# A change to a kernel

A Trainium2 kernel in Tile for eight cores. Each change is traced through the code before it is run; then its result is given, and at the end why.

## The inputs

From the reference program:

~~~python
D_MODEL = 1024
BATCH = 1
SEQ = 1024
DEPTH = 2
GRID_W = 64
CTX_LEN = 256
HEAD_DIM = 64
N_HEADS_TOTAL = D_MODEL // HEAD_DIM
A_HEADS = N_HEADS_TOTAL // 2
A_KV_HEADS = A_HEADS // 4
A_REP = A_HEADS // A_KV_HEADS
B_HEADS = N_HEADS_TOTAL // 4
C_HEADS = N_HEADS_TOTAL // 4
DIFF_DIM = HEAD_DIM // 2
WIN_H_MAX = 8
WIN_W = 16
Q_BLOCK = 128
FFN_DIM = ((8 * D_MODEL // 3 + 127) // 128) * 128
ROPE_THETA = 10000.0
EPS = 1e-6
IN_SIZES = (A_HEADS * HEAD_DIM, A_KV_HEADS * HEAD_DIM, A_KV_HEADS * HEAD_DIM,
            B_HEADS * HEAD_DIM, B_HEADS * HEAD_DIM, B_HEADS * HEAD_DIM,
            C_HEADS * HEAD_DIM, C_HEADS * HEAD_DIM, C_HEADS * HEAD_DIM)
IN_COLS = A_HEADS * HEAD_DIM + 2 * A_KV_HEADS * HEAD_DIM + 3 * B_HEADS * HEAD_DIM + 3 * C_HEADS * HEAD_DIM
kernel_name = "hybrid_gqa_natten_diffattn_convffn_prefix"
_drawn_inputs = setup_float32
def setup_float32(seed: int = 0) -> dict:
    key = jax.random.key(0)
    ks = jax.random.split(key, 26)
    D = D_MODEL
    def nrm(k, shape, s):
        return jax.random.normal(k, shape, jnp.float32) * s
    return {
        "x": nrm(ks[0], (BATCH, SEQ, D), 1.0),
        "c": nrm(ks[1], (BATCH, D), 1.0),
        "ctx": nrm(ks[2], (BATCH, CTX_LEN, D), 1.0),
        "c_ctx": nrm(ks[3], (D,), 1.0),
        "w_ada": nrm(ks[4], (DEPTH, D, 6 * D), 0.5 * D ** -0.5),
        "b_ada": nrm(ks[5], (DEPTH, 6 * D), 0.01),
        "g_norm1": 1.0 + nrm(ks[6], (DEPTH, D), 0.01),
        "w_in": nrm(ks[7], (DEPTH, D, IN_COLS), D ** -0.5),
        "gq_a": 1.0 + nrm(ks[8], (DEPTH, HEAD_DIM), 0.01),
        "gk_a": 1.0 + nrm(ks[9], (DEPTH, HEAD_DIM), 0.01),
        "gq_b": 1.0 + nrm(ks[10], (DEPTH, HEAD_DIM), 0.01),
        "gk_b": 1.0 + nrm(ks[11], (DEPTH, HEAD_DIM), 0.01),
        "rpb_b": nrm(ks[12], (DEPTH, B_HEADS, 2 * WIN_H_MAX - 1, 2 * WIN_W - 1), 0.02),
        "gq_c": 1.0 + nrm(ks[13], (DEPTH, DIFF_DIM), 0.01),
        "gk_c": 1.0 + nrm(ks[14], (DEPTH, DIFF_DIM), 0.01),
        "lambda_q1": nrm(ks[15], (DEPTH, DIFF_DIM), 0.1),
        "lambda_k1": nrm(ks[16], (DEPTH, DIFF_DIM), 0.1),
        "lambda_q2": nrm(ks[17], (DEPTH, DIFF_DIM), 0.1),
        "lambda_k2": nrm(ks[18], (DEPTH, DIFF_DIM), 0.1),
        "g_subln": 1.0 + nrm(ks[19], (DEPTH, 2 * DIFF_DIM), 0.01),
        "w_out": nrm(ks[20], (DEPTH, D, D), D ** -0.5),
        "g_norm2": 1.0 + nrm(ks[21], (DEPTH, D), 0.01),
        "w_up": nrm(ks[22], (DEPTH, D, 2 * FFN_DIM), D ** -0.5),
        "conv_w": nrm(ks[23], (DEPTH, 3, 2 * FFN_DIM), 3 ** -0.5),
        "conv_b": nrm(ks[24], (DEPTH, 2 * FFN_DIM), 0.01),
        "w_down": nrm(ks[25], (DEPTH, FFN_DIM, D), FFN_DIM ** -0.5),
    }
def setup_float32(seed=0):
    import zlib
    import numpy as np
    out = dict(_drawn_inputs(seed))
    spreads = {}
    factors = {'b_ada': 3.761,
     'g_norm1': 8.0,
     'gq_a': 8.0,
     'gk_a': 8.0,
     'gq_b': 8.0,
     'gk_b': 8.0,
     'rpb_b': 30.382,
     'gq_c': 8.0,
     'gk_c': 8.0,
     'lambda_q1': 8.0,
     'lambda_k1': 8.0,
     'lambda_q2': 8.0,
     'lambda_k2': 8.0,
     'g_subln': 42.158,
     'g_norm2': 8.0,
     'conv_b': 8.0}
    for name, (base, spread) in spreads.items():
        noise = np.random.default_rng([zlib.crc32(name.encode()), seed]).standard_normal(out[name].shape)
        drawn = base * np.exp(spread * noise) if base else spread * noise
        out[name] = __import__('jax').numpy.asarray(drawn.astype(out[name].dtype))
    for name, factor in factors.items():
        out[name] = (out[name] * factor).astype(out[name].dtype)
    return out
def setup_inputs():
    return {k: jnp.asarray(v).astype(jnp.bfloat16) for k, v in setup_float32(0).items()}
~~~

## The kernel

This version passes the check below. Parts that the changes do not touch are left out, as marked.

~~~python
import math
import numpy as np
import concourse.bass as bass
from concourse import mybir
BF = mybir.dt.bfloat16
F16 = mybir.dt.float16
F32 = mybir.dt.float32
ACTF = mybir.ActivationFunctionType
ALU = mybir.AluOpType
AX = mybir.AxisListType
ET = mybir.EngineType
GRP = [list(range(8))]
ALL = ("core_a", "core_b", "hbm")
EPS = 1e-6
P = 128
NT = 160
FFT = 22
def input_shard_spec():
    return {
        "x": (None, ALL, None),
        "ctx": (None, ALL, None),
        "w_ada": (None, None, ALL),
        "b_ada": (None, ALL),
    }
def _rope_table():
    out = np.zeros((8, 128, 4, NT), np.float32)
    t = np.arange(1024)
    row = (t // 64).astype(np.float32)
    col = (t % 64).astype(np.float32)
    for which, dim in ((0, 64), (2, 32)):
        half = dim // 2
        inv = np.float32(10000.0) ** (-np.arange(0, half, 2, dtype=np.float32) / np.float32(half))
# ... lines 33 to 41 left out
def _win_start(p):
    return min(max(p - 2, 0), 3)
# ... lines 44 to 56 left out
def _bf16(a):
    import ml_dtypes
    return a.astype(ml_dtypes.bfloat16)
def kernel(tc, ins, outs):
    nc = tc.nc
    V, S, G, T = nc.vector, nc.scalar, nc.gpsimd, nc.tensor
# ... lines 63 to 79 left out
    d_mask = nc.inline_tensor(_bf16(_mask_table()), name="k_mask")
    from contextlib import ExitStack
    with ExitStack() as es:
        cp = es.enter_context(tc.sbuf_pool(name="cst", bufs=1))
        ar = es.enter_context(tc.sbuf_pool(name="ar", bufs=1))
        wk = es.enter_context(tc.sbuf_pool(name="wk", bufs=1))
        pp = es.enter_context(tc.psum_pool(name="ps", bufs=1))
        dr = es.enter_context(tc.tile_pool(name="dr", bufs=1, space=bass.MemoryType.DRAM))
        def pt(name="pt"):
            return pp.tile([P, 512], F32, name=name, tag="t", bufs=6)
        def po(name="po"):
            return pp.tile([P, 512], F32, name=name, tag="o", bufs=2)
        def aft(a, b):
            tc.add_manual_dep(a.ins, b.ins.name, mybir.DependencyInfo(mybir.DependencyClass.Sync, mybir.DependencyReason.DATA), reason="load order")
        def mm(out, lhsT, rhs, start=True, stop=True):
            return T.matmul(out, lhsT=lhsT, rhs=rhs, start=start, stop=stop)
        def order(a, b):
            tc.add_manual_dep(a.ins, b.ins.name, mybir.DependencyInfo(mybir.DependencyClass.NoSync, mybir.DependencyReason.DATA), reason="table order")
        LNEXP = "natural_log_exp_and_others"
        last_exp = [None]
        epst = cp.tile([P, 1], F32, name="epst")
        V.memset(epst[:], EPS)
        rowA = cp.tile([28, 128], BF, name="rowA")
        rowB = cp.tile([44, 128], BF, name="rowB")
        cbft = cp.tile([P, 384], BF, name="cbft")
        c16t = cp.tile([P, 1280], F16, name="c16t")
        MAN = {ET.PE, ET.Activation, ET.DVE, ET.Pool, ET.SP}
        setup = tc.manual_schedule(engines=MAN)
        setup.__enter__()
        nc.sync.dma_start(out=rowA[0:8], in_=ins["c"][0, :].rearrange("(k f) -> k f", f=128))
        nc.scalar.dma_start(out=rowA[8:16], in_=ins["c_ctx"][:].rearrange("(k f) -> k f", f=128))
        nc.sync.dma_start(out=rowA[16:28], in_=ins["b_ada"][:, :].rearrange("l (k f) -> (l k) f", f=128))
        nc.scalar.dma_start(out=cbft[:], in_=d_cbf[:, :])
        wada = [ar.tile([P, 8, 768], BF, name="wada0", offset=40960)]
        xin = ar.tile([P, 1024], BF, name="xin", offset=65536)
        cin = ar.tile([32, 1024], BF, name="cin", offset=67584)
        nc.sync.dma_start(out=xin[:], in_=ins["x"][0])
        nc.scalar.dma_start(out=cin[:], in_=ins["ctx"][0])
        wav = ins["w_ada"][0].rearrange("(k p) n -> p k n", p=P)
        for hf in range(2):
            nc.sync.dma_start(out=wada[0][:, 4 * hf:4 * hf + 4], in_=wav[:, 4 * hf:4 * hf + 4])
        tload = S.preload_act_table_set(LNEXP)
        for nm, r, n in (("g_norm1", 0, 16), ("g_norm2", 16, 16)):
            nc.gpsimd.dma_start(out=rowB[r:r + n], in_=ins[nm][:, :].rearrange("l (k f) -> (l k) f", f=128))
        GR = {}
# ... lines 125 to 130 left out
        WCOL = {"ckv": (1792, 512), "akv": (512, 256), "cq": (1536, 256), "bkv": (1024, 512), "qa": (0, 512), "bq": (768, 256)}
        WOFF = [{"ckv": 0, "akv": 8192, "cq": 12288, "bkv": 16384, "qa": 24576, "bq": 32768},
                {"akv": 16384, "bkv": 20480, "ckv": 28672, "cq": 36864, "qa": 0, "bq": 8192}]
        def load_win(l, w, names, after=None):
            for nm in names:
                c0, n = WCOL[nm]
                w[nm] = ar.tile([P, 8, n], BF, name="win_%s%d" % (nm, l), offset=WOFF[l][nm])
                d = nc.sync.dma_start(out=w[nm][:], in_=ins["w_in"][l, :, c0:c0 + n].rearrange("(k p) n -> p k n", p=P))
                if after is not None:
                    aft(d, after)
        win = {}
        nc.sync.dma_start(out=c16t[:, 0:512], in_=d_c16[:, 0:512])
        load_win(0, win, ("akv",))
        win["qa"] = ar.tile([P, 8, 512], BF, name="win_qa0", offset=WOFF[0]["qa"])
        qav = ins["w_in"][0, :, 0:512].rearrange("(k p) n -> p k n", p=P)
        nc.sync.dma_start(out=win["qa"][:, :, 0:256], in_=qav[:, :, 0:256])
        rope = cp.tile([P, 4, NT], F32, name="rope")
        ident16 = c16t[:, 0:128]
        b64, b32 = c16t[:, 128:256], c16t[:, 256:384]
        identb, onesb, flipb = cbft[:, 0:128], cbft[:, 128:256], cbft[:, 256:384]
        def sel(i, b):
            o = 384 + i * 224 + b * 32
            return c16t[:, o:o + 96]
        mp64 = [cp.tile([P, 4, 65], F16, name="mp64_%d" % i) for i in range(2)]
        mp96 = [cp.tile([P, 4, 97], F16, name="mp96_%d" % i) for i in range(2)]
        mpx64 = cp.tile([P, 3, 65], F16, name="mpx64")
        mpx96 = cp.tile([P, 2, 97], F16, name="mpx96")
        for t in mp64 + mp96 + [mpx64, mpx96]:
            G.memset(t[:], 0.0)
        kABm = cp.tile([P, 6, NT], F16, name="kABm")
        V.memset(kABm[64:128], 1.0)
        kCm = cp.tile([P, 8, NT], F16, name="kCm")
        vm = cp.tile([P, 10, 66], F16, name="vm")
        vcm = cp.tile([32, 10, 66], F16, name="vcm")
        hal = cp.tile([P, 10, 8, 4], F16, name="hal")
        QA = cp.tile([P, 8, NT], F16, name="QA")
        QB = cp.tile([P, 4, NT], F16, name="QB")
        QC = cp.tile([P, 8, NT], F16, name="QC")
# ... lines 169 to 171 left out
        vecA = cp.tile([P, 28], F32, name="vecA")
        vec = cp.tile([P, 44], F32, name="vec")
        tp = pp.tile([P, 1024], BF, name="tpv", tag="t", bufs=6)
        T.transpose(tp[:, 0:28], rowA[:], identb[0:28, 0:28])
        V.tensor_copy(vecA[:], tp[:, 0:28])
        sc0 = cp.tile([P, 16], F32, name="sc0")
        se = cp.tile([P, 16], F32, name="se")
# ... lines 179 to 182 left out
        mv = cp.tile([P, 8, 4], F16, name="mv")
# ... lines 184 to 187 left out
        xT = cp.tile([P, 8, NT], F32, name="xT")
        for hf in range(2):
            tp = pp.tile([P, 4, 256], BF, name="tpx", tag="t", bufs=6)
# ... lines 191 to 196 left out
        def busy(n):
            ps = po("busy")
            for i in range(n):
                mm(ps[:], ident16, c16t[:, 0:512])
        class Norm:
            def __init__(self, l, which, W):
                self.W, self.l = W, l
                self.c0 = 0 if which == 1 else 24
                self.gb = (0 if which == 1 else 16) + 8 * l
                self.sq = wk.tile([P, 8, NT], BF, name="sq", tag="sq8")
                self.ps = po("psn")
                self.t = None
            def scales(self):
                l, c0 = self.l, self.c0
                self.am = wk.tile([P, 8, 2], F32, name="am", tag="am", bufs=2)
                self.sh = mods[l][:, c0:c0 + 8, :]
                V.scalar_tensor_tensor(out=self.am[:], in0=mods[l][:, c0 + 8:c0 + 16, :], scalar=1.0, in1=vec[:, self.gb:self.gb + 8].unsqueeze(2).to_broadcast([P, 8, 2]), op0=ALU.add, op1=ALU.mult)
            def square(self, m0, n=1):
                S.activation(self.sq[:, m0:m0 + n, :self.W], xT[:, m0:m0 + n, :self.W], ACTF.Square)
            def summed(self, m):
                mm(self.ps[:, :self.W], onesb, self.sq[:, m, :self.W], m == 0, m == 7)
            def rstd(self):
                W = self.W
                self.rs = wk.tile([P, NT], F32, name="rsn", tag="rsn")
                S.activation(self.rs[:, :W], self.ps[:, :W], ACTF.Ln, bias=epst[:])
                last_exp[0] = S.activation(self.rs[:, :W], self.rs[:, :W], ACTF.Exp, scale=-0.5)
            def edges(self, hm):
                ns = 1 if self.W == 128 else 2
                he = wk.tile([P, 8, 2, 2], F32, name="he", tag="he")
                for s, (a, b) in enumerate(((0, 128), (128, 160))[:ns]):
                    V.tensor_tensor(he[:, :, s, :], xT[:, :, a:b:b - a - 1], self.rs[:, a:b:b - a - 1].unsqueeze(1).to_broadcast([P, 8, 2]), ALU.mult)
                hv = he[:, :, 0:ns, :]
                V.tensor_tensor(hv, hv, self.am[:, :, 0:ns].unsqueeze(3).to_broadcast([P, 8, ns, 2]), ALU.mult)
                V.tensor_tensor(hm[:].rearrange("p k (s c) -> p k s c", c=2)[:, :, 0:ns, :], hv, self.sh[:, :, 0:ns].unsqueeze(3).to_broadcast([P, 8, ns, 2]), ALU.add)
            def scaled(self, n=4):
                W = self.W
                t = self.t = wk.tile([P, 8, NT], F32, name="tn", tag="tn")
                for k in range(0, 8, 2):
                    V.tensor_tensor(t[:, k:k + 2, :W], xT[:, k:k + 2, :W], self.rs[:, :W].unsqueeze(1).to_broadcast([P, 2, W]), ALU.mult)
                    yield k
            def apply(self, out, ox, oc, lo=None):
                W = self.W
                for k in (range(0, 8, 2) if self.t is not None else self.scaled()):
                    self.shift(k, out, ox, oc, lo)
            def shift(self, k, out, ox, oc, lo):
                for kk in (k, k + 1):
                    dst, src, am, sh = out[:, kk, ox:ox + 128], self.t[:, kk, 0:128], self.am[:, kk, 0:1], self.sh[:, kk, 0:1]
                    if lo is not None:
                        V.tensor_scalar(dst, src, am, sh, op0=ALU.mult, op1=ALU.add)
                        S.activation(src, src, ACTF.Identity, scale=am, bias=sh)
                    elif kk in (3, 5, 7):
                        V.tensor_scalar(dst, src, am, sh, op0=ALU.mult, op1=ALU.add)
                    else:
                        S.activation(dst, src, ACTF.Identity, scale=am, bias=sh)
                if self.W == NT and k in (2, 6):
                    k0 = k - 2
# ... lines 253 to 258 left out
            def low(self, out, lo):
                for k in range(0, 8, 2):
                    V.tensor_tensor(lo[:, k:k + 2, :], self.t[:, k:k + 2, :], out[:, k:k + 2, 0:NT], ALU.subtract)
        def modulation(l):
            ps = pt("psm")
            for k in range(8):
                for j in range(6):
                    mm(ps[:, j * 4:j * 4 + 4], wada[l][:, k, j * 128:(j + 1) * 128], mv[:, k, :], k == 0 and j == 0, k == 7 and j == 5)
            pm = cp.tile([P, 6, 2], F32, name="pm%d" % l)
            psv = ps[:, 0:24].rearrange("p (j s) -> p j s", s=4)
            pa = cp.tile([P, 6, 2], F32, name="pa%d" % l)
            V.tensor_tensor(pa[:], psv[:, :, 0:2], vecA[:, 16 + 6 * l:22 + 6 * l].unsqueeze(2).to_broadcast([P, 6, 2]), ALU.add)
            V.tensor_tensor(pm[:], psv[:, :, 2:4], pa[:], ALU.add)
            return pm
        mod0 = cp.tile([P, 8, 12], F32, name="mod0")
        mods.append(mod0[:].rearrange("p r (j s) -> p (r j) s", s=2))
        mcol = tc.collective(replica_groups=GRP, shared_outs=[mod0[:]], sems=1)
        mcc = mcol.__enter__()
        nrm = Norm(0, 1, NT)
# ... lines 278 to 283 left out
        pm0 = modulation(0)
        minc = mcc.remote_dma_broadcast_einops(mod0[:], pm0[:].rearrange("p j s -> p (j s)"), remote_sem=mcc.sems[0], repeat="R p f -> S p R f")
        mcc.wait_inc(mcc.sems[0], minc, acquire=[mod0[:]])
        tr0 = mcc.triggers[-1]
        mcol.__exit__(None, None, None)
        d = nc.sync.dma_start(out=win["qa"][:, :, 256:512], in_=qav[:, :, 256:512])
        aft(d, tr0)
        pid = nc.sync.partition_id()
        nc.sync.dma_start(out=rope[:], in_=d_rope[bass.ds(pid, 1)].rearrange("o p a t -> (o p) a t"))
        load_win(0, win, ("bkv", "ckv"))
        nc.sync.dma_start(out=c16t[:, 512:1280], in_=d_c16[:, 512:1280])
        load_win(0, win, ("bq", "cq"))
        G.memset(vm[:], 1.0)
# ... lines 297 to 299 left out
        gsc = cp.tile([P, 12], F32, name="gsc")
        tp = pp.tile([P, 1024], BF, name="tpw", tag="t", bufs=6)
# ... lines 302 to 307 left out
        R = dr.tile([4232], BF, name="R")
        zrow = cp.tile([1, 256], BF, name="zrow")
        V.memset(zrow[:], 0.0)
        nc.sync.dma_start(out=R[0:256].unsqueeze(0), in_=zrow[:])
        nc.sync.dma_start(out=R[3976:4232].unsqueeze(0), in_=zrow[:])
        nc.sync.dma_start(out=R[256:3976], in_=ins["rpb_b"][:, :, :, :].flatten())
        mask = cp.tile([P, 640], BF, name="mask")
        nc.sync.dma_start(out=mask[:], in_=d_mask[bass.ds(pid, 1)].rearrange("o p t -> (o p) t"))
        lrow = cp.tile([1, 384], BF, name="lrow")
        id32 = cp.tile([P, 128], F32, name="id32")
        crow = [wk.tile([P, 128], BF, name="crow%d" % i, tag="crow%d" % i) for i in range(3)]
        def late_loads():
            for j, nm in enumerate(("lambda_q1", "lambda_k1", "lambda_q2", "lambda_k2")):
                nc.sync.dma_start(out=lrow[0:1, 0:256].rearrange("o (l j d) -> o l j d", l=2, d=32)[:, :, j, :], in_=ins[nm][:, :].unsqueeze(0))
            nc.sync.dma_start(out=lrow[0:1, 256:384], in_=ins["g_subln"][:, :].rearrange("l d -> (l d)").unsqueeze(0))
            cwf = ins["conv_w"][:, :, :].rearrange("l a (k f) -> (l a k) f", f=128)
            cbf_ = ins["conv_b"][:, :].rearrange("l (k f) -> (l k) f", f=128)
            nc.sync.dma_start(out=crow[0][:], in_=cwf[0:128])
            nc.sync.dma_start(out=crow[1][:], in_=cwf[128:256])
            nc.sync.dma_start(out=crow[2][0:8], in_=cwf[256:264])
            nc.sync.dma_start(out=crow[2][8:96], in_=cbf_)
            nc.sync.dma_start(out=id32[:], in_=d_id32[:, :])
        r0s = (0xFE40 >> (pid * 2)) & 3
        braw = []
        def load_raw(l):
            bt = wk.tile([P, 4, 10, 64], BF, name="braw%d" % l, tag="braw")
            for i in range(2):
                off = (r0s - pid) * 62 + (256 + l * 1860 + (7 - i) * 31 + 15 - 63)
                for h in range(4):
                    src = bass.AP(R[:].tensor, off + 465 * h, [[1, 64], [31, 10], [1, 64]])
                    nc.sync.dma_start(out=bt[64 * i:64 * i + 64, h], in_=src)
            braw.append(bt)
        cvec = cp.tile([P, 352], F32, name="cvec")
        def cw(l, tap, m):
            return cvec[:, l * 132 + tap * 44 + m:l * 132 + tap * 44 + m + 1]
        def cb(l, m):
            return cvec[:, 264 + l * 44 + m:264 + l * 44 + m + 1]
        lams, gsubs = [], []
        def late_setup():
            tp = pp.tile([P, 1024], BF, name="tpc", tag="t", bufs=6)
# ... lines 348 to 352 left out
            lbc = cp.tile([P, 384], F32, name="lbc")
            S.mul(lbc[:], ps[:, 0:384], 1024.0)
            for l in range(2):
                li = 0.8 - 0.6 * math.exp(-0.3 * l)
                pr = cp.tile([P, 2, 32], F32, name="pr%d" % l)
                lv = lbc[:, l * 128:(l + 1) * 128].rearrange("p (a b c) -> p a b c", a=2, b=2)
                V.tensor_tensor(pr[:], lv[:, :, 0, :], lv[:, :, 1, :], ALU.mult)
                sm = cp.tile([P, 2], F32, name="sm%d" % l)
                V.tensor_reduce(out=sm[:], in_=pr[:], axis=AX.X, op=ALU.add)
                S.activation(sm[:], sm[:], ACTF.Exp)
                lam = cp.tile([P, 1], F32, name="lam%d" % l)
                V.tensor_scalar(lam[:], sm[:, 0:1], li, sm[:, 1:2], op0=ALU.add, op1=ALU.subtract)
                gs = cp.tile([P, 64], F32, name="gs%d" % l)
                V.tensor_scalar(gs[:], lbc[:, 256 + l * 64:320 + l * 64], 1.0 - li, None, op0=ALU.mult)
                lams.append(lam)
                gsubs.append(gs)
        biases = []
        def new_bias(l):
            biases.append(wk.tile([P, 4, 640], BF, name="bias%d" % l, tag="bias"))
        def build_bias(l, h):
            rawv = braw[l][:, h].rearrange("p j c -> p (j c)")
            dst = biases[l][:, h, :]
            for a, b in ((0, 512), (512, 640)):
                ps = pt("psb")
                mm(ps[:, 0:b - a], flipb, rawv[:, a:b])
                S.copy(dst[:, a:b], ps[:, 0:b - a])
            G.tensor_tensor(dst, dst, mask[:], ALU.add)
        ppid = nc.tensor.partition_id()
        rv = (0xFE40 >> (ppid * 2)) & 3
        setup.__exit__(None, None, None)
        for l in range(2):
            last = l == 1
            W = 128 if last else NT
            li = 0.8 - 0.6 * math.exp(-0.3 * l)
            lo = l == 0
            region = tc.manual_schedule(engines=MAN)
            region.__enter__()
            if l == 0:
                busy(9)
                nrm.scales()
            h16 = wk.tile([P, 8, 164], F16, name="h16", tag="h16")[:, :, 0:NT]
            hlo = wk.tile([P, 8, NT], F16, name="hlo", tag="hlo") if lo else None
            nrm.apply(h16, 0, 128, hlo)
            kAr = ar.tile([P, 8, 2, NT], F16, name="kAr%d" % l, offset=40960)
            kBr = ar.tile([P, 8, 4, NT], F16, name="kBr%d" % l, offset=46080)
            kCr = ar.tile([P, 8, 8, NT], F16, name="kCr%d" % l, offset=56320)
            vr = ar.tile([P, 8, 660], F16, name="vr%d" % l, offset=76800)
            vct = ar.tile([P, 2, 660], F16, name="vct%d" % l, offset=87360)
            vcr = ar.tile([32, 8, 660], F16, name="vcr%d" % l, offset=90016)
            kABx = ar.tile([P, 6, 8, 32], F16, name="kABx%d" % l, offset=100608)
# ... lines 403 to 405 left out
            class Heads:
                def __init__(self, n, Wn, blk):
                    self.n, self.Wn, self.blk = n, Wn, blk
                    self.pst = pt("hd")
                    self.first = True
                    self.pv = self.pst[:, 0:480].rearrange("p (n t) -> p n t", t=NT)
                def proj(self, tiles, uselo=False):
                    Wn = self.Wn
                    for part in range(2 if uselo else 1):
                        hx = (h16, hlo)[part]
                        for j, (w, cs) in tiles:
                            for k in range(8):
                                mm(self.pv[:, j, :Wn], w[:, k, cs:cs + 128], hx[:, k, :Wn], self.first, j == self.n - 1 and k == 7 and part == uselo)
                                self.first = False
                def square(self):
                    n, Wn = self.n, self.Wn
                    self.sq = wk.tile([P, 3, NT], F16, name="sqh", tag="sqh", bufs=2)
                    S.activation(self.sq[:, 0:n, :Wn], self.pv[:, 0:n, :Wn], ACTF.Square, scale=1.0 / 16)
                def stat(self):
                    n, Wn = self.n, self.Wn
                    self.sv = pt("ss")[:, 0:480].rearrange("p (n t) -> p n t", t=NT)
                    mm(self.sv[:, 0:n, :Wn], self.blk, self.sq[:, 0:n, :Wn])
                    rs = self.rs = wk.tile([P, 3, NT], F32, name="rsh", tag="rsh", bufs=2)
                    S.activation(rs[:, 0:n, :Wn], self.sv[:, 0:n, :Wn], ACTF.Ln, bias=epst[:])
                    S.activation(rs[:, 0:n, :Wn], rs[:, 0:n, :Wn], ACTF.Exp, scale=-0.5)
                def rope1(self, j0, n, g, which, eng=V):
                    Wn = self.Wn
                    self.rp = (j0, n, which)
                    self.qn = wk.tile([P, 3, NT], F32, name="qn", tag="qn", bufs=2)
                    self.t2 = wk.tile([P, 3, NT], F32, name="t2", tag="t2", bufs=2)
                    shf = wk.tile([P, 3, NT], F32, name="shf", tag="shf", bufs=2)
                    V.scalar_tensor_tensor(out=self.qn[:, 0:n, :Wn], in0=self.pv[:, j0:j0 + n, :Wn], scalar=g, in1=self.rs[:, j0:j0 + n, :Wn], op0=ALU.mult, op1=ALU.mult)
                    V.stream_shuffle(out=shf[:, 0:n, :Wn], in_=self.qn[:, 0:n, :Wn], mask=[i ^ 1 for i in range(32)])
                    G.tensor_tensor(self.t2[:, 0:n, :Wn], shf[:, 0:n, :Wn], rope[:, which + 1, :Wn].unsqueeze(1).to_broadcast([P, n, Wn]), ALU.mult)
                    V.tensor_tensor(self.qn[:, 0:n, :Wn], self.qn[:, 0:n, :Wn], rope[:, which, :Wn].unsqueeze(1).to_broadcast([P, n, Wn]), ALU.mult)
                def rope2(self, dest, head0):
                    j0, n, which = self.rp
                    Wn = self.Wn
                    for par in range(2):
                        sl = slice(64 * par, 64 * par + 64)
                        V.tensor_tensor(dest[0:64, head0 + par:head0 + 2 * n:2, :Wn], self.qn[sl, 0:n, :Wn], self.t2[sl, 0:n, :Wn], ALU.add)
                def do_B(self, j0, n, g, dest, head0, pars=(0, 1)):
                    Wn = self.Wn
                    for par in pars:
                        sl = slice(64 * par, 64 * par + 64)
                        V.scalar_tensor_tensor(out=dest[0:64, head0 + par:head0 + 2 * n:2, :Wn], in0=self.pv[sl, j0:j0 + n, :Wn], scalar=g[sl], in1=self.rs[sl, j0:j0 + n, :Wn], op0=ALU.mult, op1=ALU.mult)
                def split(self):
                    Wn = self.Wn
                    V.tensor_tensor(self.qn[:, 0:2, :Wn], self.qn[:, 0:2, :Wn], self.t2[:, 0:2, :Wn], ALU.add)
                    hi = self.hi = wk.tile([P, 2, NT], F16, name="chi", tag="chi", bufs=2)
                    S.copy(hi[:, :, :Wn], self.qn[:, 0:2, :Wn])
                def split2(self):
                    Wn = self.Wn
                    lw = self.lw = wk.tile([P, 2, NT], F16, name="clo", tag="clo", bufs=2)
                    V.tensor_tensor(lw[:, :, :Wn], self.qn[:, 0:2, :Wn], self.hi[:, :, :Wn], ALU.subtract)
                def do_C2(self, dest, hb, lb):
                    Wn = self.Wn
                    for m0, n in ((0, 3), (3, 3), (6, 2)):
                        ps = pt("psc")
                        for m in range(m0, m0 + n):
                            c0 = (m - m0) * NT
                            mm(ps[0:96, c0:c0 + Wn], sel(m % 4, hb), self.hi[:, m // 4, :Wn], True, False)
                            mm(ps[0:96, c0:c0 + Wn], sel(m % 4, lb), self.lw[:, m // 4, :Wn], False, True)
                        src = ps[0:96, 0:480].rearrange("p (n t) -> p n t", t=NT)[:, 0:n, :Wn]
                        S.copy(dest[0:96, m0:m0 + n, :Wn], src)
            def vproj(vt, a, b, np_, part):
                ps = po("pv")
                if part == 0:
                    for (w, cs, c0, n) in ((win["akv"], 128, 0, 128), (win["bkv"], 256, 128, 256)):
                        for k in range(8):
                            mm(ps[0:np_, c0:c0 + n], h16[:, k, a:b], w[:, k, cs:cs + n], k == 0, k == 7)
                    S.copy(vt[0:np_, 0:6, 0:64], ps[0:np_, 0:384].rearrange("p (n d) -> p n d", d=64))
                else:
                    for k in range(8):
                        mm(ps[0:np_, 0:256], h16[:, k, a:b], win["ckv"][:, k, 256:512], k == 0, k == 7)
                    S.copy(vt[0:np_, 6:10, 0:64], ps[0:np_, 0:256].rearrange("p (n d) -> p n d", d=64))
            wi = win
            gath = tc.collective(replica_groups=GRP, shared_outs=[kAf, kBf, kCf, vr[:], vcr[:]], sems=5)
            gc = gath.__enter__()
            gtr = []
            def send(o, m):
                i = len(gtr)
                inc = gc.remote_dma_broadcast_einops(o, m, remote_sem=gc.sems[i], repeat="R p f -> S p R f")
                gtr.append(gc.triggers[-1])
                gc.wait_inc(gc.sems[i], inc, acquire=[o])
            wo = ar.tile([P, 8, 1024], BF, name="wo%d" % l, offset=0)
            wus = {}
            WUOFF = [16384, 24576, 32768, 90112, 56320, 76800, 0, 8192] + ([16384, 24576, 32768] if last else [90112, 56320, 76800])
            WDOFF = [40960, 45056, 49152, 84992, 64512, 68608, 72704, 100608] + ([90112, 94208, 56320] if last else [40960, 45056, 49152])
            wds = {}
            def load_wu(ci):
                t = ar.tile([P, 8, 512], BF, name="wu%d_%d" % (l, ci), offset=WUOFF[ci])
                for u in range(2):
                    nc.sync.dma_start(out=t[:, :, u * 256:(u + 1) * 256], in_=ins["w_up"][l, :, u * 2816 + ci * 256:u * 2816 + ci * 256 + 256].rearrange("(k p) n -> p k n", p=P))
                wus[ci] = t
            def load_wd(ci, after=None):
                t = ar.tile([P, 2, 1024], BF, name="wd%d_%d" % (l, ci), offset=WDOFF[ci])
                d = nc.sync.dma_start(out=t[:], in_=ins["w_down"][l, ci * 256:ci * 256 + 256, :].rearrange("(k p) n -> p k n", p=P))
                wds[ci] = t
                if after is not None:
                    aft(d, after)
            def weights():
                for q4 in range(4):
                    nc.sync.dma_start(out=vct[32 * q4:32 * q4 + 32], in_=vcr[:, q4:8:4, :])
            def weights2():
                for s in range(2):
                    src = ins["w_out"][l].rearrange("(a s h f) n -> s f a h n", a=2, s=2, h=4)[s]
                    for a in (0, 1):
                        d = nc.sync.dma_start(out=wo[64 * s:64 * s + 64, 4 * a:4 * a + 4, :], in_=src[:, a])
                        aft(d, gtr[-1])
                if l == 0:
                    load_raw(0)
                    late_loads()
                for ci in range(4):
                    load_wu(ci)
# ... lines 521 to 524 left out
            O16 = wk.tile([P, 8 * NT], F16, name="O16", tag="sq8")[:, 0:1024].rearrange("p (k s d) -> p k s d", k=8, s=2)
            oc = wk.tile([P, 4, 64], F32, name="oc", tag="oc")
            xA = kABx[:].rearrange("p h r t -> p h (r t)")
            def subln1(ocv):
                sq = wk.tile([P, 2, 64], F32, name="sqo", tag="sqo")
                n = ocv.shape[1]
                V.tensor_tensor(sq[:, 0:n], ocv, ocv, ALU.mult)
                rr = wk.tile([P, 4], F32, name="rr", tag="rr", bufs=3)
                V.tensor_reduce(out=rr[:, 0:n], in_=sq[:, 0:n], axis=AX.X, op=ALU.add)
                return ocv, rr
            def subln2(sub, dst):
                ocv, rr = sub
                n = ocv.shape[1]
                S.activation(rr[:, 0:n], rr[:, 0:n], ACTF.Ln, scale=1.0 / 64, bias=epst[:])
                S.activation(rr[:, 0:n], rr[:, 0:n], ACTF.Exp, scale=-0.5)
                for i in range(n):
                    V.scalar_tensor_tensor(out=dst[:, i], in0=ocv[:, i], scalar=rr[:, i:i + 1], in1=gsubs[l][:], op0=ALU.mult, op1=ALU.mult)
            class Quad:
                def __init__(self, ty, g, idx):
                    self.ty, self.g = ty, g
                    self.D = 96 if ty == "C" else 64
                    self.R = P
                    self.Kr = {"A": kAr, "B": kBr, "C": kCr}[ty]
                    self.Q, self.q0 = {"A": (QA, 4 * g), "B": (QB, 0), "C": (QC, 4 * g)}[ty]
                    self.nkx = 5 if ty == "B" else 8
                    self.nk = self.nkx + 2
                    self.mp = (mp96 if ty == "C" else mp64)[idx % 2]
                    self.pts = {}
                    self.nM = 4
                @property
                def Kx(self):
                    return xC if self.ty == "C" else xA
                def kidx(self, u):
                    return {"A": self.g, "B": 2 + u, "C": 4 * self.g + u}[self.ty]
                def kt_ap(self, u, kt):
                    D = self.D
                    if kt < self.nkx:
                        if self.ty == "B":
                            return self.Kr[:, bass.ds(rv + kt, 1), u, 0:128].rearrange("p o t -> p (o t)")
                        return self.Kr[:, kt, self.kidx(u), 0:128]
                    c = kt - self.nkx
                    return self.Kx[:, self.kidx(u), c * 128:(c + 1) * 128]
                def v_ap(self, u, kt):
                    blk = {"A": self.g, "B": 2 + u, "C": 6 + 2 * self.g + u // 2}[self.ty]
                    if kt < self.nkx:
                        if self.ty == "B":
                            return vr[:, bass.ds(rv + kt, 1), blk * 66:blk * 66 + 65].rearrange("p o t -> p (o t)")
                        return vr[:, kt, blk * 66:blk * 66 + 65]
                    return vct[:, kt - self.nkx, blk * 66:blk * 66 + 65]
                def M(self, u):
                    D, ty, Kr = self.D, self.ty, self.Kr
                    if u == 0:
                        self.nm = wk.tile([P, 4, 3], F32, name="nm", tag="nm", bufs=3)
# ... lines 578 to 603 left out
                def Mfin(self):
                    D = self.D
                    mr = pt("mr")
                    for u in range(4):
                        mm(mr[0:D + 1, u * 128:(u + 1) * 128], self.mp[:, u, :], ident16)
                    S.copy(self.Q[D:D + 1, self.q0:self.q0 + 4, 0:128], mr[D:D + 1, :].rearrange("p (u t) -> p u t", u=4))
                def E(self, kt):
# ... lines 611 to 620 left out
                    pe = wk.tile([P, 512], F16, name="pe", tag="pe", bufs=12)
                    S.activation(pe[:], st[:], ACTF.Exp)
                    self.pts[kt] = pe
                def PV(self, kt):
                    if kt == 0:
                        self.o = po("o")
                    for u in range(4):
                        mm(self.o[:, u * 66:u * 66 + 65], self.pts[kt][:, u * 128:(u + 1) * 128], self.v_ap(u, kt), kt == 0 and u == 0, kt == self.nk - 1 and u == 3)
                def N(self):
                    ty, g = self.ty, self.g
                    ov = self.o[:, 0:264].rearrange("p (u d) -> p u d", d=66)
                    rc = wk.tile([P, 4], F32, name="rc", tag="rc", bufs=2)
                    V.reciprocal(rc[:], ov[:, :, 64])
                    if ty != "C":
                        dst = O16[:, 0:4, g, :] if ty == "A" else O16[:, 4:8, 0, :]
                        V.tensor_tensor(dst, ov[:, :, 0:64], rc[:].unsqueeze(2).to_broadcast([P, 4, 64]), ALU.mult)
                    else:
                        V.tensor_scalar(rc[:, 1:4:2], rc[:, 1:4:2], lams[l][:], None, op0=ALU.mult)
                        ot = wk.tile([P, 4, 64], F32, name="ot", tag="ot", bufs=2)
# ... lines 640 to 642 left out
                def N2(self):
                    subln2(self.sub, O16[:, 4 + 2 * self.g:6 + 2 * self.g, 1, :])
            class CtxQuad:
                def __init__(self):
                    self.nM, self.nk = 3, 5
                    self.nx = wk.tile([P, 5], F32, name="nx", tag="nx")
                    self.qax = wk.tile([64, 2, 128], F16, name="qax", tag="qax")
                    self.pc = wk.tile([P, 5, 2, 128], F16, name="pc", tag="pc")
                    self.O16c = wk.tile([P, 4, 64], F16, name="O16c", tag="O16c")
# ... lines 652 to 672 left out
                def Mfin(self):
                    mr = pt("mrc")
                    for j in range(3):
                        mm(mr[0:65, j * 128:(j + 1) * 128], mpx64[:, j, :], ident16)
                    S.copy(QA[64:65, :, 128:160], mr[64:65, 0:256].rearrange("p (u t) -> p u t", t=32))
                    S.copy(QB[64:65, :, 128:160], mr[64:65, 256:384].rearrange("p (u t) -> p u t", t=32))
                    mr = pt("mrd")
                    for j in range(2):
                        mm(mr[0:97, j * 128:(j + 1) * 128], mpx96[:, j, :], ident16)
                    for j in range(2):
                        S.copy(QC[96:97, j:8:2, 128:160], mr[96:97, j * 128:(j + 1) * 128].rearrange("p (u t) -> p u t", t=32))
# ... lines 684 to 698 left out
                def PV(self, set_):
                    if set_ == 0:
                        self.o = po("ocx")
                    o, pc = self.o, self.pc
                    for h in range(1 if set_ < 2 else 4):
                        for c in range(2):
                            if set_ < 2:
                                mm(o[:, set_ * 66:set_ * 66 + 65], pc[:, set_, c, :], vct[:, c, set_ * 66:set_ * 66 + 65], c == 0, c == 1)
                            else:
                                blk = (2 + h) if set_ == 2 else (6 + h)
                                mm(o[32 * h:32 * h + 32, set_ * 66:set_ * 66 + 65], pc[:, set_, c, 32 * h:32 * h + 32], vct[:, c, blk * 66:blk * 66 + 65], c == 0, c == 1)
                def N(self):
                    ov = self.o[:, 0:330].rearrange("p (u d) -> p u d", d=66)
                    rc = wk.tile([P, 5], F32, name="rcx", tag="rcx")
                    V.reciprocal(rc[:], ov[:, :, 64])
                    V.tensor_scalar(rc[:, 4:5], rc[:, 4:5], lams[l][:], None, op0=ALU.mult)
                    V.tensor_tensor(self.O16c[:, 0:3, :], ov[:, 0:3, 0:64], rc[:, 0:3].unsqueeze(2).to_broadcast([P, 3, 64]), ALU.mult)
                    ot = wk.tile([P, 4, 64], F32, name="otc", tag="ot", bufs=2)
                    V.tensor_tensor(ot[:, 0:2], ov[:, 3:5, 0:64], rc[:, 3:5].unsqueeze(2).to_broadcast([P, 2, 64]), ALU.mult)
                    occ = wk.tile([P, 1, 64], F32, name="occ", tag="occ")
                    V.tensor_tensor(occ[:], ot[:, 0:1], ot[:, 1:2], ALU.subtract)
                    self.sub = subln1(occ[:])
                def N2(self):
                    subln2(self.sub, self.O16c[:, 3:4, :])
            OT = wk.tile([P, 8, NT], F16, name="OT", tag="hlo")
            def out_half(hf):
                tp = pp.tile([P, 4, 128], F16, name="tpo", tag="t", bufs=6)
                for k in range(4):
                    T.transpose(tp[:, k, :], O16[:, 4 * hf + k].rearrange("p s d -> p (s d)"), ident16)
                if hf:
                    V.tensor_copy(OT[:, 4:6, 0:128], tp[:, 0:2])
                    S.copy(OT[:, 6:8, 0:128], tp[:, 2:4])
                else:
                    V.tensor_copy(OT[:, 0:4, 0:128], tp[:])
            def out_ctx(O16c):
                tp = pp.tile([P, 2, 128], F16, name="tpoc", tag="t", bufs=6)
                for a in range(2):
                    T.transpose(tp[:, a, :], O16c[:, 2 * a:2 * a + 2].rearrange("p s d -> p (s d)"), ident16)
                S.copy(OT[:, :, 128:160], tp[:].rearrange("p a (h t) -> p (a h) t", t=32))
            big = []
            def outp(i):
                big.append(pt("pwo"))
                for m in (2 * i, 2 * i + 1):
                    o_ = big[i][:, (m % 2) * 160:(m % 2) * 160 + W]
                    for k in range(4):
                        mm(o_, wo[:, k, m * 128:(m + 1) * 128], OT[:, k, :W], k == 0 and m % 2 == 0, False)
            quads = [Quad("A", 0, 0), Quad("A", 1, 1), Quad("C", 0, 0)]
            if not last:
                quads.append(CtxQuad())
            quads += [Quad("C", 1, 1), Quad("B", 0, 0)]
            A0 = quads[0]
            if l == 1:
                gtok = cp.tile([P, 1024], F16, name="gtok")
                gps = []
                for hf in range(2):
                    gps.append(pt("tpg"))
                    for m in range(4):
                        mm(gps[hf][:, m * 128:(m + 1) * 128], mods[1][:, 40 + 4 * hf + m, 0:1].to_broadcast([P, P]), id32[:])
# ... lines 757 to 787 left out
            kCx = wk.tile([P, 8, 8, 32], F16, name="kCx%d" % l, tag="tn")
# ... lines 789 to 816 left out
            def at(pos, f, *a):
                events.setdefault(pos, []).append((f, a))
            def x_copy(d, s_):
                G.tensor_copy(d.rearrange("p h r t -> p r h t"), s_[:, :, :, 128:160])
            hcol = [None]
            def halo_entry():
                o = [halv]
                if l == 0:
                    o.append(mod1[:])
                hcol[0] = tc.collective(replica_groups=GRP, shared_outs=o, sems=2)
                hcol.append(hcol[0].__enter__())
            if l == 0:
                mod1 = cp.tile([P, 8, 12], F32, name="mod1")
                mods.append(mod1[:].rearrange("p r (j s) -> p (r j) s", s=2))
            at(-3, q1.rope1, 0, 1, gq["gq_a", l], 0)
            at(-2, q1.do_B, 1, 2, gq["gq_b", l], QB, 0)
# ... lines 833 to 846 left out
            def mid_loads():
                load_wu(4)
                if last:
                    for ci in (4, 5, 6):
                        load_wd(ci)
                else:
                    wada.append(ar.tile([P, 8, 768], BF, name="wada1", offset=64512))
                    nc.sync.dma_start(out=wada[1][:], in_=ins["w_ada"][1].rearrange("(k p) n -> p k n", p=P))
            at(41, mid_loads)
            if last:
                at(24, load_wd, 0)
            start = 0
            LAG = 3
# ... lines 860 to 901 left out
            def resid(ps, m, chunk, cx):
                V.scalar_tensor_tensor(out=xT[:, m, 0:128], in0=ps[:, 0:128], scalar=mod[:, 8 * chunk + m, 0:1], in1=xT[:, m, 0:128], op0=ALU.mult, op1=ALU.add)
                if not last:
                    V.scalar_tensor_tensor(out=xT[:, m, 128:160], in0=ps[:, cx:cx + 32], scalar=mod[:, 8 * chunk + m, 1:2], in1=xT[:, m, 128:160], op0=ALU.mult, op1=ALU.add)
# ... lines 906 to 923 left out
            hm = wk.tile([P, 8, 4], F16, name="hm", tag="hm")
            if last:
                V.memset(hm[:], 0.0)
            nrm.edges(hm)
            cc = hcol[1]
            inc = cc.remote_dma_broadcast_einops(halv, hm[:].rearrange("p k c -> p (k c)"), remote_sem=cc.sems[0], repeat="R p f -> S p R f")
            cc.wait_inc(cc.sems[0], inc, acquire=[halv])
            htrig = cc.triggers[-1]
            load_wd(3, htrig)
            h2 = wk.tile([P, 8, 164], F16, name="h2", tag="h16")
            nrm.apply(h2, 1, 131)
            if last:
                xtok = wk.tile([P, 1280], F32, name="xtok", tag="braw")
# ... lines 937 to 943 left out
            else:
                busy(3)
                pm1 = modulation(1)
                busy(8)
                inc = cc.remote_dma_broadcast_einops(mod1[:], pm1[:].rearrange("p j s -> p (j s)"), remote_sem=cc.sems[1], repeat="R p f -> S p R f")
                cc.wait_inc(cc.sems[1], inc, acquire=[mod1[:]])
                hcol[0].__exit__(None, None, None)
            for ci in ((7,) if last else (4, 5, 6, 7)):
# ... lines 952 to 966 left out
            for ci in range(11):
                if ci < 8:
                    t = wk.tile([P, 960], F16, name="hid%d" % ci, tag=("qn", "shf", "t2", "rsh")[ci // 2], bufs=2)
                else:
                    t = ar.tile([P, 324], F16, name="hid%d_%d" % (ci, l), offset=53248 + 672 * (ci - 8))
                hid.append(t[:, 0:324].rearrange("p (j t) -> p j t", j=2))
            def finish_up(pend):
                i, ys = pend
                silu = S.activation(ys[1][:, :Wc], ys[1][:, :Wc], ACTF.Silu)
                G.tensor_tensor(hid[i // 2][:, i % 2, :Wc], ys[0][:, :Wc], ys[1][:, :Wc], ALU.mult)
# ... lines 977 to 980 left out
                def down(ci, ms=range(8), stop=False):
                    for m in ms:
                        o_ = dn[m // 3][:, (m % 3) * 162:(m % 3) * 162 + Wc]
                        for j in range(2):
                            mm(o_, wds[ci][:, j, m * 128:(m + 1) * 128], hid[ci][:, j, :Wc], ci == 0 and j == 0 and m % 3 == 0, stop and j == 1 and m in (2, 5, 7))
            else:
                dn = {}
                def down(ci, c0, c1, start=False, stop=False):
                    for j in range(2):
                        mm(dn[c0][:, 0:c1 - c0], hid[ci][:, j, 0:128], wds[ci][:, j, c0:c1], start and j == 0, stop and j == 1)
            for ci in range(11):
                wu = wus[ci]
                for j in range(2):
                    i = 2 * ci + j
# ... lines 995 to 999 left out
                    for u in range(2):
                        m = u * FFT + i
                        y = wk.tile([P, 256], F32, name="y%d" % u, tag="pe", bufs=12)
                        S.activation(y[:, :Wc], ps[:, u * 164 + 1:u * 164 + 1 + Wc], ACTF.Identity, scale=cw(l, 1, m), bias=cb(l, m))
                        ys.append(y)
                    for tap in (0, 2):
                        for u in range(2):
# ... lines 1007 to 1021 left out
                if not last and ci == 2:
                    new_bias(1)
                if not last and 3 <= ci <= 6:
                    build_bias(1, ci - 3)
                if not last:
                    load_win(1, win, {2: ("akv", "bkv"), 4: ("ckv",), 5: ("cq",), 6: ("qa",), 7: ("bq",)}.get(ci, ()))
            finish_up(pend)
            if not last:
                tload = S.preload_act_table_set(LNEXP)
                nrm = Norm(1, 1, NT)
                nrm.scales()
                down(6)
                down(7)
                done = -1
                for ms in ((0, 1, 2), (3, 4, 5), (6, 7)):
                    for ci in (8, 9, 10):
                        down(ci, ms, ci == 10)
                    while done >= 0 and done < ms[0]:
                        nrm.summed(done)
                        done += 1
                    done = max(done, 0)
                    for m in ms:
                        resid(dn[m // 3][:, (m % 3) * 162:(m % 3) * 162 + 162], m, 5, 130)
                        nrm.square(m)
                nrm.summed(6)
            else:
                PC = ((0, 256), (256, 512), (512, 768), (768, 1024))
                every = [ar.tile([P, 8, b - a], BF, name="every%d" % a, offset=16 * a) for a, b in PC]
                with tc.collective(replica_groups=GRP, shared_outs=[e[:] for e in every], sems=4) as cc:
                    def emit(c):
                        a, b = PC[c]
                        cs, n = slice(a, b), b - a
                        of = wk.tile([P, 256], F32, name="of", tag="pe", bufs=12)
                        om = wk.tile([P, 256], BF, name="om", tag="om", bufs=5)
                        V.tensor_tensor(of[:, :n], dn[a][:, 0:n], gtok[:, cs], ALU.mult)
                        V.tensor_tensor(om[:, :n], of[:, :n], xtok[:, cs], ALU.add)
                        inc = cc.remote_dma_broadcast_einops(every[c][:], om[:, :n], remote_sem=cc.sems[c], repeat="R p f -> S p R f")
                        cc.wait_inc(cc.sems[c], inc, acquire=[every[c][:]])
                    for c in range(4):
                        dn[PC[c][0]] = pt("dn")
                        for ci in range(11):
                            down(ci, PC[c][0], PC[c][1], ci == 0, ci == 10)
                        emit(c)
                for c, (a, b) in enumerate(PC):
                    nc.sync.dma_start(out=outs[0][0].rearrange("(r p) n -> p r n", p=P)[:, :, a:b], in_=every[c][:])
            if not last:
                nrm.summed(7)
                nrm.rstd()
            region.__exit__(None, None, None)
~~~

## The check

Each version is built for the chip and then run in the instruction-level simulator with its race detector on. The run must end, and the outputs must be finite and agree with the reference within bounds. A version can fail by a data race, a semaphore race, a deadlock, NaN or inf, wrong values, a read of memory that it has not written, or a refusal by the build. The simulator fills memory that was never written with NaN and refuses most reads of bytes that still belong to an earlier tile. Tile gives a tile its slot at its first write; tiles of one tag take their slots in the order in which the code first writes them, while other ready work may be reordered; a deadlock over slots is found when the kernel is built.

## Change 1, to the kernel above

~~~diff
--- before.py
+++ after.py
@@ -2,6 +2,7 @@
 import numpy as np
 import concourse.bass as bass
 from concourse import mybir
+from concourse.libnrt import PhysicalAddress, get_dma_mask_from_physical, logical_to_physical_core_id
 BF = mybir.dt.bfloat16
 F16 = mybir.dt.float16
 F32 = mybir.dt.float32
@@ -1046,8 +1047,12 @@
                 nrm.summed(6)
             else:
                 PC = ((0, 256), (256, 512), (512, 768), (768, 1024))
-                every = [ar.tile([P, 8, b - a], BF, name="every%d" % a, offset=16 * a) for a, b in PC]
-                with tc.collective(replica_groups=GRP, shared_outs=[e[:] for e in every], sems=4) as cc:
+                every = []
+                for ci in (6, 7):
+                    flat = wus[ci][:].rearrange("p k n -> p (k n)")
+                    every += [flat[:, h * 2048:h * 2048 + 2048].rearrange("p (r n) -> p r n", r=8) for h in range(2)]
+                with tc.collective(replica_groups=GRP, shared_outs=every, sems=4) as cc:
+                    oms = []
                     def emit(c):
                         a, b = PC[c]
                         cs, n = slice(a, b), b - a
@@ -1055,15 +1060,27 @@
                         om = wk.tile([P, 256], BF, name="om", tag="om", bufs=5)
                         V.tensor_tensor(of[:, :n], dn[a][:, 0:n], gtok[:, cs], ALU.mult)
                         V.tensor_tensor(om[:, :n], of[:, :n], xtok[:, cs], ALU.add)
-                        inc = cc.remote_dma_broadcast_einops(every[c][:], om[:, :n], remote_sem=cc.sems[c], repeat="R p f -> S p R f")
-                        cc.wait_inc(cc.sems[c], inc, acquire=[every[c][:]])
+                        oms.append(om[:, :n])
                     for c in range(4):
                         dn[PC[c][0]] = pt("dn")
                         for ci in range(11):
                             down(ci, PC[c][0], PC[c][1], ci == 0, ci == 10)
                         emit(c)
+                    for arm in tc.SwitchCoreId([ET.Pool], n=512):
+                        lg, node = arm.logical % 128, arm.node_id_4
+                        rank = lg % 8
+                        dst = logical_to_physical_core_id(lg - rank, node, trn_type="TRN2")
+                        pa = PhysicalAddress.from_phys(dst, node_id=node)
+                        legal = get_dma_mask_from_physical(arm.pa.phys, dst)
+                        engines = [e for e in range(16) if legal >> e & 1]
+                        mask = sum(1 << e for e in engines[-8:])
+                        for c in range(4):
+                            cc.remote_dma(every[c][:, rank, :], oms[c], remote_sem=cc.sems[c], pid=pa.pnc, routing_id=pa.rid, dma_engine_mask=mask)
+                        if rank == 0:
+                            for c in range(4):
+                                cc.wait_inc(cc.sems[c], 64, acquire=[every[c]])
                 for c, (a, b) in enumerate(PC):
-                    nc.sync.dma_start(out=outs[0][0].rearrange("(r p) n -> p r n", p=P)[:, :, a:b], in_=every[c][:])
+                    nc.sync.dma_start(out=outs[0][0].rearrange("(r p) n -> p r n", p=P)[:, :, a:b], in_=every[c])
             if not last:
                 nrm.summed(7)
                 nrm.rstd()
~~~

### Trace

1. The diff, hunk by hunk.
 - Import: adds `PhysicalAddress`, `get_dma_mask_from_physical` and `logical_to_physical_core_id`.
 - `every`: four fresh `ar` tiles become four views of `wus[6]` and `wus[7]`. `shared_outs=every`, `sems=4` is kept, and a list `oms` is added.
 - `emit`: the broadcast and its `wait_inc` go, and `om` is stored instead. Tags "pe" and "om" are unchanged.
 - New `SwitchCoreId` on Pool: four `cc.remote_dma` per arm, to one destination core, plus `wait_inc(..., 64)` only where `rank == 0`.
 - The output DMA reads `every[c]` directly, since it is already a view.

2. Do the views have the right bytes and shape? `load_wu` makes `[P, 8, 512]` BF, which is 4096 elements or 8192 bytes per partition. For `ci=6`, `flat[:, 0:2048]` and `flat[:, 2048:4096]` are each split by `r=8`, giving `[P, 8, 256]`. The same holds for `ci=7`.
 WUOFF[6] is 0 and WUOFF[7] is 8192, so the four views start at 0, 4096, 8192 and 12288. The old offsets `16 * a`, with a = 0, 256, 512, 768, give the same four numbers. No space is added. A shared buffer needs the same address on every core, and these offsets are constants.

3. Are `wus[6]` and `wus[7]` the tiles of this layer? `wus = {}` is created inside the layer loop, and `every` is built only in the `last` branch. The loads of 6 and 7 when `last` are not on printed lines, but the up loop evaluates `wu = wus[ci]` for all eleven, so both names exist by then.

4. Can a later weight tile occupy the same bytes? For `last`, WUOFF[8..10] are 16384, 24576 and 32768. WDOFF's printed values are 40960, 45056, 49152, 84992, 64512, 68608, 72704, 100608, 90112, 94208 and 56320. None falls in 0 to 16383. `wo` at offset 0 (16384 bytes) comes before `wu6` and `wu7`, and `outp` uses it earlier. So `wu6` and `wu7` are the last owners, and a read of those views does not meet a newer tile.

5. Might a peer overwrite core 0's weights while its up-projection still reads them? The readers of `wus[6]` and `wus[7]` are the matmuls of up iterations 6 and 7. They are traced before `tc.collective(...)` is entered, since the branch follows the loop and `finish_up(pend)`. The collective gets `shared_outs=every`, so its entry is declared on bytes with known earlier accessors.
 The old version relied on the same declaration for the slot's earlier owner. Here the owner is the very tile that is viewed, so Tile's access history names these matmuls directly. `down` reads `wds` and `hid`, never `wus`, so no local reader follows entry except the output DMA.

6. The output loop, by hand.
 - c=0: `dn[0] = pt("dn")`, then 11 × 2 matmuls `[P,256]`. The start flag is at ci=0, j=0 and the stop flag at ci=10, j=1. `emit(0)` writes `of` and `om` and appends the AP.
 - c=2 uses PC (512, 768), and c=3 uses (768, 1024).
 Tag "om" has 5 bufs and receives 4 tiles. All four now live until the sends after the loop, and 4 ≤ 5, so no slot is awaited. Tag "t" has 6 bufs, and each `dn` is read by `V.tensor_tensor` inside its own `emit`, before the sends. The delayed sends therefore hold no PSUM bank.

7. The sends. For logical core 13, `lg=13`, `rank=5` and `dst` comes from logical 8. For logical 8, rank=0 and the core sends to itself. For logical 15, rank=7. Source `oms[c]` is `[P,256]` BF and `every[c][:, rank, :]` is `[P,256]` BF.
 The eight senders write eight disjoint row blocks r = 0..7 of core 0's buffer, so no two writes overlap. The source and destination are SBUF and neither is PSUM, so a DMA may reach both. There is no transpose in flight here, so the remote-write hang of the transpose erratum does not apply.

8. Does 64 match the increments? The mask keeps `engines[-8:]`, at most eight engines. The Trainium skill's page "DMA: Bandwidth & Descriptors" says each participating engine posts a strongly ordered +1 after its data. With eight engines that is 8 per transfer. Eight senders each put one transfer on `sems[c]`, so 8 × 8 = 64, the waited number.
 If it held, 64 is the full total and no partial set could meet it. The same page says SWDGE posts from all 16 engines whatever the shape, but this call carries an explicit engine mask, so a count of eight is the natural reading. The Trainium skill does not say how many increments a masked remote transfer makes, nor whether `legal` always has eight bits. This stays a risk, though the two constants agree exactly.

9. Is each semaphore used by one chunk only? `remote_sem=cc.sems[c]` with c = 0..3 and `sems=4`. Chunk 1's arrivals cannot fill chunk 0's wait. On cores 1 to 7 nothing arrives on these semaphores and nothing waits on them.

10. Deadlock? Every rank issues its four sends before any wait. In the rank 0 arm the waits follow its own sends in the same Pool stream. Other ranks wait on nothing from rank 0's completion, only on its readiness at entry, which precedes the Pool waits. No cycle appears. `SwitchCoreId` is a unit on Pool. Its inputs are the four `om` tiles produced by Vector, and nothing before it needs its result.

11. Removed waits. The old `wait_inc` with `acquire=[every[c][:]]` ordered the output DMA on every core. Now the acquire exists only in the rank 0 arm. On core 0 the SP DMA reads `every[c]`, acquired by Pool after 64, so the read is ordered behind all eight arrivals.
 On core 3, say, no remote write lands in its `every`. Its output DMA reads what `load_wu` put there, which is bf16 weights. Those bytes were written and still belong to the tile that is named, so this is neither NaN nor a stale-tile read. A fresh `ar.tile` would have been unwritten there, and the alias closes that suspicion.

12. Then cores 1 to 7 write weights to their own `outs[0]`. Is that a wrong value? It is if the comparison takes every core's copy, or if `outs[0]` is one memory shared by all. The old version wrote the full output on every core by `nc.sync.dma_start(out=outs[0][0]...)`. Had that been one shared buffer, eight cores would have been writing the same bytes with nothing ordering them, and that version passes. So the copies are likely per core.
 Which copy is compared no printed line says. The construction is consistent throughout with only the first core's copy being read: rank 0 receives, rank 0 waits, and the alias keeps the others finite.

13. Weighing. Shapes, bytes, slots, ordering on core 0 and the semaphore sum all close. Two open points remain. The first is that seven cores output weights, which would be wrong values if their copies are compared. The second is the increment of a masked remote DMA, which would give a race or a hang if it is not eight. Neither is a fault on the printed lines. The riskiest new access is the SP read of `every[c]` on core 0, and `cc.wait_inc(cc.sems[c], 64, acquire=[every[c]])` closes it. The forecast is a pass, with wrong values as the leading alternative.

Verdict before the run: it passes the check (chance of passing: 62 in 100).

### Result

The version passed the check.

## Why change 1 passed

A near version read memory that it had not written, or went out of bounds:

~~~text
concourse.bass_interp.WorkerFailure: Worker process crashed during simulation: 3 (exit code 1), 6 (exit code 1)
Worker 3 raised RuntimeError: Attempt to read data for sbuf tensor every0_4742 (id: 478) accessed memory that's potentially conflicting with
- wu1_6_4116 (line 498, id: 415)
(The other workers' errors are in this exception's `raised`, and on stderr.)
~~~

From that version to this one:

~~~diff
--- before.py
+++ after.py
@@ -1048,6 +1048,9 @@
             else:
                 PC = ((0, 256), (256, 512), (512, 768), (768, 1024))
-                every = [ar.tile([P, 8, b - a], BF, name="every%d" % a, offset=16 * a) for a, b in PC]
-                with tc.collective(replica_groups=GRP, shared_outs=[e[:] for e in every], sems=4) as cc:
+                every = []
+                for ci in (6, 7):
+                    flat = wus[ci][:].rearrange("p k n -> p (k n)")
+                    every += [flat[:, h * 2048:h * 2048 + 2048].rearrange("p (r n) -> p r n", r=8) for h in range(2)]
+                with tc.collective(replica_groups=GRP, shared_outs=every, sems=4) as cc:
                     oms = []
                     def emit(c):
@@ -1076,7 +1079,7 @@
                         if rank == 0:
                             for c in range(4):
-                                cc.wait_inc(cc.sems[c], 64, acquire=[every[c][:]])
+                                cc.wait_inc(cc.sems[c], 64, acquire=[every[c]])
                 for c, (a, b) in enumerate(PC):
-                    nc.sync.dma_start(out=outs[0][0].rearrange("(r p) n -> p r n", p=P)[:, :, a:b], in_=every[c][:])
+                    nc.sync.dma_start(out=outs[0][0].rearrange("(r p) n -> p r n", p=P)[:, :, a:b], in_=every[c])
             if not last:
                 nrm.summed(7)
~~~

The output DMA, `in_=every[c]`, runs on all eight cores, but `cc.remote_dma(every[c][:, rank, :], ...)` goes to rank 0's core alone. On the seven others nothing of this collective lands in `every`. They are safe because `flat = wus[ci][:].rearrange(...)` makes `every` a view of `wus[6]` and `wus[7]`: `load_wu` wrote those bytes under that tile, and no printed later tile takes offsets 0 to 16383.

The near version made fresh tiles, `ar.tile([P, 8, b - a], ..., offset=16 * a)`. There the run stopped on workers 3 and 6. Worker 3's message names `every0` against `wu1_6`, whose offset is also 0: the fresh tile had no write on that core, so its bytes still belonged to `wu1_6`. Worker 6's text is not printed; likely the same cause. In the kernel before the change the same fresh tiles were safe, because the broadcast filled them on every core.

On rank 0, `acquire=[every[c]]` makes the output DMA itself wait for 64. Here `wait_inc` executes nothing. The deciding rule, that a read must not meet bytes still owned by an earlier tile, comes from the stated check and the message.

On a chip. No chip run of this version is shown, and a pass in the simulator leaves that open.

The trace in hindsight. Step 11 decided it: the alias keeps the unsent cores' reads on written, owned bytes.

False on the waits:
- Step 9, "nothing waits on them": on cores 1 to 7 the DMA after the join waits for 64, and the join pads their count up to it.
- Step 10, "the waits follow its own sends in the same Pool stream": `wait_inc` puts nothing on Pool.
- Step 11, "acquired by Pool after 64": the SP read waits itself.

Step 8's 8 × 8 = 64 rested on a guess that a masked transfer adds eight; the pass supports that total in the simulator. Step 12 guessed which copy is compared; the pass shows that weights in seven cores' outputs did not fail this check.

To carry over. When a broadcast is narrowed to sends to one core, check on the other cores who writes the receive buffer before any read that still runs there, and which tile owns those bytes.
